# A change to a kernel

A Trainium2 kernel in raw Bass. Each change is traced through the code before it is run; then its result is given, and at the end why.

## The inputs

From the reference program:

~~~python
D_MODEL = 1024
BATCH = 1
SEQ = 256
DEPTH = 2
DEC_BATCH = 8
DEC_SEQ = 8
PAST_LEN = 2048
PAGE_SIZE = 128
D_MIX = 2 * D_MODEL
HG_WIDTH = D_MIX // 2
HG_KDIM = 128
HG_HEADS = HG_WIDTH // HG_KDIM
HG_VDIM = HG_WIDTH // HG_HEADS
HG_CHUNK = 32
LB_FLOOR = 1e-30
M_DINNER = D_MIX - HG_WIDTH
M_HEADDIM = 64
M_HEADS = M_DINNER // M_HEADDIM
M_DSTATE = 128
M_GROUPS = 2
CONV_W = 4
CONV_DIM = M_DINNER + 2 * M_GROUPS * M_DSTATE
M_CHUNK = 64
DT_MIN = 0.001
DT_MAX = 0.1
D_FF = 2816
EPS = 1e-6
PROJ_SIZES = (HG_HEADS * HG_KDIM, HG_HEADS * HG_KDIM, HG_HEADS * HG_VDIM, HG_HEADS * HG_VDIM, M_DINNER, CONV_DIM, M_HEADS)
D_PROJ = sum(PROJ_SIZES)
PROJ_SPLITS = tuple(int(s) for s in np.cumsum(PROJ_SIZES)[:-1])
kernel_name = "hymba_hgrn2_mamba2_macaron_step"
_drawn_inputs = setup_inputs
def setup_inputs(seed: int = 0) -> dict:
    key = jax.random.key(seed)
    ks = jax.random.split(key, 24)
    f32 = jnp.float32
    def nrm(k, shape, fan):
        return jax.random.normal(k, shape, f32) * (fan ** -0.5)
    def gauss(k, shape, s=1.0):
        return jax.random.normal(k, shape, f32) * s
    dt = jnp.exp(jax.random.uniform(ks[9], (DEPTH, M_HEADS), f32) * (math.log(DT_MAX) - math.log(DT_MIN)) + math.log(DT_MIN))
    return {
        "x_prompt": gauss(ks[0], (BATCH, SEQ, D_MODEL)),
        "x_sample": gauss(ks[1], (DEC_BATCH, DEC_SEQ, D_MODEL)),
        "state_hgrn": gauss(ks[2], (DEPTH, DEC_BATCH, HG_HEADS, HG_KDIM, HG_VDIM), 0.5),
        "state_ssm": gauss(ks[3], (DEPTH, DEC_BATCH, M_HEADS, M_HEADDIM, M_DSTATE), 0.5),
        "state_conv": gauss(ks[4], (DEPTH, DEC_BATCH, CONV_W - 1, CONV_DIM)),
        "w_in": nrm(ks[5], (DEPTH, D_MODEL, D_PROJ), D_MODEL),
        "hg_lb_logits": gauss(ks[6], (DEPTH, HG_HEADS * HG_KDIM)),
        "conv_w": nrm(ks[7], (DEPTH, CONV_W, CONV_DIM), CONV_W),
        "conv_b": gauss(ks[8], (DEPTH, CONV_DIM), 0.02),
        "dt_bias": dt + jnp.log(-jnp.expm1(-dt)),
        "a_log": jnp.log(jax.random.uniform(ks[10], (DEPTH, M_HEADS), f32, minval=1.0, maxval=16.0)),
        "d_skip": 1.0 + gauss(ks[11], (DEPTH, M_HEADS), 0.1),
        "hg_norm_w": 1.0 + gauss(ks[12], (DEPTH, HG_WIDTH), 0.05),
        "ssm_norm_w": 1.0 + gauss(ks[13], (DEPTH, M_DINNER), 0.05),
        "w_out": nrm(ks[14], (DEPTH, D_MIX, D_MODEL), D_MIX),
        "ffn1_w_gate": nrm(ks[15], (DEPTH, D_MODEL, D_FF), D_MODEL),
        "ffn1_w_up": nrm(ks[16], (DEPTH, D_MODEL, D_FF), D_MODEL),
        "ffn1_w_down": nrm(ks[17], (DEPTH, D_FF, D_MODEL), D_FF),
        "ffn2_w_gate": nrm(ks[18], (DEPTH, D_MODEL, D_FF), D_MODEL),
        "ffn2_w_up": nrm(ks[19], (DEPTH, D_MODEL, D_FF), D_MODEL),
        "ffn2_w_down": nrm(ks[20], (DEPTH, D_FF, D_MODEL), D_FF),
        "norm_gain": 1.0 + gauss(ks[21], (DEPTH, 6, D_MODEL), 0.05),
    }
def setup_inputs(seed=0):
    import zlib
    import numpy as np
    out = dict(_drawn_inputs(seed))
    spreads = {}
    factors = {}
    for name, (base, spread) in spreads.items():
        noise = np.random.default_rng([zlib.crc32(name.encode()), seed]).standard_normal(out[name].shape)
        drawn = base * np.exp(spread * noise) if base else spread * noise
        out[name] = __import__('jax').numpy.asarray(drawn.astype(out[name].dtype))
    for name, factor in factors.items():
        out[name] = (out[name] * factor).astype(out[name].dtype)
    return out
~~~

## The kernel

This version passes the check below. Parts that the changes do not touch are left out, as marked.

~~~python
from contextlib import ExitStack
import concourse.bass as bass
from concourse import mybir
F32 = mybir.dt.float32
F32R = mybir.dt.float32r
I32 = mybir.dt.int32
U8 = mybir.dt.uint8
ACT = mybir.ActivationFunctionType
ALU = mybir.AluOpType
ds = bass.ds
P = 128
LAYERS = 2
D = 1024
DT_ = D // P
SEQ = 256
NB, SL = 8, 8
NS = NB * SL
T = SEQ + NS
FF = 2816
FT = FF // P
KD = 128
HH_ = 8
HG = 4
MH, HD = 16, 64
PAIRS = MH // 2
CT = 12
# ... lines 27 to 29 left out
XBW = PADP + NB * PADS
# ... lines 31 to 39 left out
U_IN = U_DOWN1 + FT // 2
U_OUT = U_IN + 26
U_UP2 = U_OUT + 8
U_DOWN2 = U_UP2 + FT
UNITS = U_DOWN2 + FT // 2
LEVELS = (1, 2, 4, 8, 16, 32, 64)
SLOT_HEADS = (2, 1, 1)
# ... lines 47 to 53 left out
TILES = ((0, 128), (128, 128), (256, 64))
TURNS = (0, 2, 1)
# ... lines 56 to 60 left out
    def __init__(self, ctx, nc, name, per_layer, before=0):
        self.sem = ctx.enter_context(nc.semaphore(name))
        self.per_layer, self.before = per_layer, before
    def after(self, l, n):
        return l * self.per_layer + (n + self.before)
# ... lines 66 to 68 left out
def build(nc, a, o, ctx):
    base = (nc.sbuf_base + 31) // 32 * 32
    top = nc.sbuf_usable_end
    def place(name, shape, dtype, at):
        size = 4 if dtype in (F32, F32R, I32) else 1
        n = size
        for s in shape[1:]:
            n *= s
        assert at + n <= top, (name, at + n, top)
        return nc.alloc_sbuf_tensor_at(name, shape, dtype, offset=at), (at + n + 31) // 32 * 32
# ... lines 79 to 84 left out
    at_hh = at
# ... lines 86 to 108 left out
    DTR, _ = place("DTR", [MH, T], F32, at_cumt)
# ... lines 110 to 137 left out
    YROW, _ = place("YROW", [P, 3, D], F32, at_sg)
# ... lines 139 to 142 left out
    PRE1, _ = place("PRE1", [P, HG, T], F32, at_hh + 8 * T * 4)
    KF1, _ = place("KF1", [P, HG, T], F32, at_hh + 12 * T * 4)
    QF1, _ = place("QF1", [P, HG, T], F32, at_hl + 8 * T * 4)
    VF1, _ = place("VF1", [P, HG, T], F32, at_hl + 12 * T * 4)
    GO1, _ = place("GO1", [P, HG, T], F32, at_hl + 4 * T * 4)
# ... lines 148 to 150 left out
    SQO, _ = place("SQO", [P, HG, T], F32, at_w)
    FS, _ = place("FS", [P, HG, T], F32, at_w)
    RTO, _ = place("RTO", [P, T], F32, at_w + HG * T * 4)
    QM, _ = place("QM", [P, 2, HG, P], F32, e)
    VF0, e = place("VF0", [P, HG, T], F32, e)
    PROJ = ((PRE0, KF0, QF0, VF0, GO0), (PRE1, KF1, QF1, VF1, GO1))
# ... lines 157 to 164 left out
    tail = 16 * T * 4
# ... lines 166 to 173 left out
    ACC0, _ = place("ACC0", [P, 4, XBW], F32, at_acc)
    ACC1, ea = place("ACC1", [P, 4, XBW], F32, at_apr)
    ACC2, ea = place("ACC2", [P, 4, XBW], F32, ea)
    assert ea <= at_ktok
# ... lines 178 to 180 left out
    XC, e = place("XC", [P, CT, T], F32, e)
    Z, _ = place("Z", [P, PAIRS, T], F32, at_hl + 8 * T * 4)
    at_dtx = e
    DTX, e = place("DTX", [P, 3, MH * HD], F32, e)
    BTOK, ebt = place("BTOK", [P, 3, 2 * P], F32, e)
    GM, em = place("GM", [P, 3, 2, P], F32, at_hh + tail + NB * KD * 4)
    assert em <= at_hl
    CROW, ec = place("CROW", [NB * 3 * 4, CT * P // 4], F32, at_hh + tail + (NB + HG) * KD * 4)
    assert ec <= at_hl
    CS, _ = place("CS", [P, CT, 27], F32, at_ktok)
    SIN2, e6 = place("SIN2", [P, NB, KD], F32, at_acc)
    WXB, e6 = place("WXB", [P, MH * HD], F32, e6)
    assert e6 <= at_acc + 2 * 4 * XBW * 4
# ... lines 194 to 200 stand in the diff
    ST, _ = place("ST", [P, 2, 2, 2, P], F32, ebt)
    STS, e7 = place("STS", [NS, 2, 2, NS], F32, e6)
    DEC, e7 = place("DEC", [P, 2, NB], F32, e7)
    ECX, e7 = place("ECX", [P, 2, MH], F32, e7)
    assert e7 <= at_acc + 2 * 4 * XBW * 4
    YX, e4 = place("YX", [P, 2, 2, HD], F32, at_xh)
# ... lines 207 to 214 stand in the diff
    def gain(l, i, k):
        return PALL[:, l, C_GAIN + 8 * i + k:C_GAIN + 8 * i + k + 1]
    def col(c):
        return PAR[:, c:c + 1]
    def sig(name, per_layer=0, before=0):
        return Signal(ctx, nc, name, per_layer, before)
# ... lines 221 to 233 left out
    unit_done = sig("unit_done", UNITS, 2)
# ... lines 235 to 273 left out
    hs_stored = tuple(sig(f"hs_stored{s}", 2 * 16 * n, 16) for s, n in enumerate(SLOT_HEADS))
# ... lines 275 to 301 left out
    rem_ready = sig("rem_ready", 3)
# ... lines 303 to 308 left out
    z_ready = sig("z_ready", 4)
    acc_ready = sig("acc_ready", CT)
    tap_ready = sig("tap_ready", 3 * CT)
    xc_ready = sig("xc_ready", 6)
    cs_ready = sig("cs_ready", 2)
    csturn_ready = sig("csturn_ready", 1)
    co_ready = sig("co_ready", 1)
    co_stored = sig("co_stored", 32)
# ... lines 317 to 323 stand in the diff
    ht1p_ready = sig("ht1p_ready", 1)
    ht1_ready = sig("ht1_ready", 1)
    span_ready = sig("span_ready", 2 * PAIRS)
    seg_ready = sig("seg_ready", PAIRS)
    e_ready = sig("e_ready", 4 * PAIRS)
    st_ready = sig("st_ready", 2 * PAIRS)
    ms_in = tuple(sig(f"ms_in{s}", 16 * n) for s, n in enumerate((3, 3, 2)))
    ms_stored = tuple(sig(f"ms_stored{s}", 16 * n, 16) for s, n in enumerate((3, 3, 2)))
# ... lines 332 to 334 left out
    cm_ready = sig("cm_ready", 3)
# ... lines 336 to 358 left out
    def unit(u0, i=None, step=2):
        if i is None:
            return u0 % 2, u0, u0 // 2
        return u0 % 2, i * step + u0, i * (step // 2) + u0 // 2
    @block.sync
    def _(sp):
        sp.dma_start(XROW[:, 0:2, :], a["x_prompt"][0].rearrange("(n p) d -> p n d", p=P)).then_inc(x_rows_in.sem, 16)
        sp.dma_start(XROW[0:NS, 2, :], a["x_sample"].rearrange("b t d -> (b t) d")).then_inc(x_rows_in.sem, 16)
        def fetch_columns(l, w, u, c0):
            slot, n, _ = u
# ... lines 369 to 371 left out
        def fetch_rows(l, w, u, r0):
            slot, n, _ = u
            sp.wait_ge(lo_ready.sem, lo_ready.after(l, n) + (1 - 2))
            src = w[ds(l, 1), ds(r0, 256), :].rearrange("o (k p) c -> p (o k) c", p=P)
            sp.dma_start(RAW[:, slot, :].rearrange("p (k c) -> p k c", c=D), src).then_inc(raw_landed[slot].sem, 16)
# ... lines 377 to 396 left out
        for l in range(LAYERS):
            ffn(l, U_UP1, U_DOWN1, "ffn1_w_gate", "ffn1_w_up", "ffn1_w_down")
            for g in range(2):
                for c, c0 in enumerate((COL_F, COL_Q, COL_V, COL_GO)):
                    for s in range(2):
                        fetch_columns(l, a["w_in"], unit(U_IN + 2 * c + s, g, 8), g * 512 + (c0 + 256 * s))
            for first, n, c0 in ((U_IN + 16, 3, COL_X), (U_IN + 22, 2, COL_Z)):
                for i in range(n):
                    for s in range(2):
                        fetch_columns(l, a["w_in"], unit(first + s, i), i * 512 + (c0 + 256 * s))
            for s in hs_stored:
# ... lines 408 to 422 stand in the diff
            ffn(l, U_UP2, U_DOWN2, "ffn2_w_gate", "ffn2_w_up", "ffn2_w_down")
        for c in range(4):
            d = slice(2 * P * c, 2 * P * c + 2 * P)
            sp.wait_ge(yout_ready.sem, 2 * c + 2)
            sp.dma_start(o["y_prompt"][0, :, d].rearrange("(n p) d -> p n d", p=P), YROW[:, 0:2, d]).then_inc(y_stored.sem, 16)
            sp.dma_start(o["y_sample"].rearrange("b t d -> (b t) d")[:, d], YROW[0:NS, 2, d]).then_inc(y_stored.sem, 16)
        sp.wait_ge(y_stored.sem, 128)
    @block.gpsimd
    def _(pool):
        nc.gpsimd.iota(IT[:], pattern=[[1, P]], base=0, channel_multiplier=0).then_inc(iota_done.sem, 1)
        nc.gpsimd.iota(IS[:], pattern=[[0, P]], base=0, channel_multiplier=1).then_inc(iota_done.sem, 1)
        nc.gpsimd.iota(IBK[:], pattern=[[-SL, NB]], base=0, channel_multiplier=1).then_inc(iota_done.sem, 1)
        def blocked(src, n):
            return (src.rearrange("p (o v) -> p o v", o=1).broadcast_to([NS, NB // 2, n]),
                    BLK4[:].rearrange("p (b o) -> p b o", o=1).broadcast_to([NS, NB // 2, n]))
        def parted_queries(l, g):
# ... lines 439 to 441 left out
            for r in range(2):
                c = slice(SL * r, SL * r + SL)
                nc.gpsimd.tensor_copy(
                    QM[:, r].rearrange("p h (j c) -> p h j c", c=32)[:, :, :, c],
                    W[:, 0, :, SEQ:T].rearrange("p h (j c) -> p h j c", c=2 * SL)[:, :, :, c]).then_inc(qm_ready.sem, 1)
        def hgrn(l, g):
            if g == 0:
                pool.wait_ge(unit_done.sem, unit_done.after(l, U_IN + 1))
# ... lines 450 to 456 left out
            for h in range(HG):
# ... lines 458 to 470 left out
                nc.gpsimd.tensor_tensor(
                    s[:], s[:],
                    PROJ[g][0][:, h, SEQ + SL - 1:T:SL].rearrange("p (b o) -> p b o", o=1).broadcast_to([P, NB, KD]),
                    ALU.mult).then_inc(decayed.sem, 1)
        def blocked_keys(g):
            nc.gpsimd.tensor_tensor(
                BMK[:], BTOK[0:NS, 2, g * P:(g + 1) * P].rearrange("p (o v) -> p o v", o=1).broadcast_to([NS, NB // 2, P]),
                BLK4[:].rearrange("p (b o) -> p b o", o=1).broadcast_to([NS, NB // 2, P]), ALU.mult).then_inc(bmk_ready.sem, 1)
        def mamba(l):
            pool.wait_ge(xb_ready.sem, xb_ready.after(l, 12))
            pool.wait_ge(upd_ready.sem, upd_ready.after(l, 8))
            nc.gpsimd.tensor_tensor(CS[:, :, 0:3], XB[:, :, SEQ:PADP],
                                    ONES[:, 0:1].rearrange("p (a b) -> p a b", a=1).broadcast_to([P, CT, 3]),
                                    ALU.mult).then_inc(cs_ready.sem, 1)
# ... lines 485 to 492 stand in the diff
                nc.gpsimd.tensor_tensor(
                    WX[0:tn, n, :].rearrange("p (h d) -> p h d", d=HD),
# ... lines 495 to 512 stand in the diff
                s = SIN[i % 3]
                nc.gpsimd.tensor_tensor(
                    s[:], s[:],
                    DEC[:, i % 2].rearrange("p (b o) -> p b o", o=1).broadcast_to([P, NB, P]),
                    ALU.mult).then_inc(sdecayed.sem, 1)
                if i == 3:
                    pool.wait_ge(supd_ready.sem, supd_ready.after(l, 4))
                    blocked_keys(1)
# ... lines 521 to 537 left out
    def _(act):
        def copy(out, in_, scale=1.0):
            return nc.scalar.activation(out, in_, ACT.Copy, scale=scale)
        def split_hi(l, u):
            slot, n, k = u
            act.wait_ge(raw_landed[slot].sem, raw_landed[slot].after(l, k * 16 + 16))
            act.wait_ge(unit_done.sem, unit_done.after(l, n) + (1 - 2))
            copy(WH[:, slot, :], RAW[:, slot, :]).then_inc(hi_ready.sem, 1)
        def ahead(u):
            return u[0], u[1] + 2, u[2] + 1
# ... lines 548 to 560 left out
        for s in (s2_stored, *hs_stored, *ms_stored, *sp_stored):
            copy(FREE[:], EPST[:]).then_inc(s.sem, 16)
            act.wait_ge(s.sem, 16)
        for n in (0, 2):
            t0, tn = TILES[n]
# ... lines 566 to 580 left out
        def pre_norm(l, i):
# ... lines 582 to 591 left out
            if i == 1:
                for c in range(4):
                    act.wait_ge(xn_ready.sem, xn_ready.after(l, 2 * c + 2))
                    copy(XH[:, 2 * c:2 * c + 2], XN[:, 2 * c:2 * c + 2]).then_inc(xh_ready.sem, 1)
        def post_norm(l, i, last_unit):
            nc.scalar.preload_act_table_set("natural_log_exp_and_others")
            for m in range(DT_):
                if m < DT_ - 1:
                    act.wait_ge(bank_done.sem, bank_done.after(l, 7 * i + m + 1))
                else:
                    act.wait_ge(unit_done.sem, unit_done.after(l, last_unit + 1))
# ... lines 603 to 608 left out
        def ffn(l, f, up, down):
            def pair(j, par, gate, up_):
                act.wait_ge(unit_done.sem, unit_done.after(l, gate[1]) + 1)
                split_hi(l, ahead(gate))
                act.wait_ge(gr_ready.sem, gr_ready.after(l, j) + 1)
                nc.scalar.activation(SG[:, par], SG[:, par], ACT.Silu).then_inc(sg_ready.sem, 1)
                split_hi(l, ahead(up_))
                act.wait_ge(h_ready.sem, h_ready.after(l, j) + 1)
                copy(HH[:, ds(j * 2 - 22 * f, 2), :], HF[:, par]).then_inc(hh_ready.sem, 1)
# ... lines 618 to 620 left out
            act.wait_ge(unit_done.sem, unit_done.after(l, up + 20) + 1)
            split_hi(l, unit(up + 22))
            act.wait_ge(gr_ready.sem, gr_ready.after(l, 11 * f + 11))
            nc.scalar.activation(SG[:, 0], SG[:, 0], ACT.Silu).then_inc(sg_ready.sem, 1)
            split_hi(l, unit(up + 23))
            act.wait_ge(h_ready.sem, h_ready.after(l, 11 * f + 11))
            copy(HH[:, 20:22, :], HF[:, 0]).then_inc(hh_ready.sem, 1)
# ... lines 628 to 635 left out
        def hgrn_state_in(l, g, h):
            s = h % 3
            act.wait_ge(hs_stored[s].sem, hs_stored[s].after(l, 16 * (g * SLOT_HEADS[s] + h // 3)))
# ... lines 639 to 641 left out
        def projected(l, g, c):
            u = unit(U_IN + 8 * g + c)
            act.wait_ge(unit_done.sem, unit_done.after(l, u[1]) + 1)
# ... lines 645 to 657 left out
            elif c < 4:
                copy(qf[:, h], ps, QSCALE).then_inc(q_ready.sem, 1)
            elif c < 6:
                copy(vf[:, h], ps).then_inc(v_ready.sem, 1)
            else:
                nc.scalar.activation(go[:, h], ps, ACT.Silu).then_inc(go_ready.sem, 1)
        def conv_input(l, j):
            u = unit(U_IN + 16 + j)
            act.wait_ge(unit_done.sem, unit_done.after(l, u[1]) + 1)
# ... lines 667 to 669 left out
            copy(XB[:, 2 * j:2 * j + 2, CW - 1:PADP], PS[:, 6:8, 0:SEQ]).then_inc(xb_ready.sem, 1)
            copy(XB[:, 2 * j:2 * j + 2, PADP:].rearrange("p c (b j) -> p c b j", j=PADS)[:, :, :, CW - 1:],
                 PS[:, 6:8, SEQ:T].rearrange("p c (b j) -> p c b j", j=SL)).then_inc(xb_ready.sem, 1)
        def values(l, g):
            for j, n in enumerate(TURNS):
                tn = TILES[n][1]
                act.wait_ge(vturn_ready.sem, vturn_ready.after(l, g * 3 + j + 1))
                copy(VTOK[0:tn, n, :], PS[0:tn, 4 + j % 2, :]).then_inc(vtok_ready.sem, 1)
        def newest_tap(l, q):
# ... lines 679 to 682 left out
            for c in range(4):
                k = 4 * q + c
                nc.scalar.activation(ACC[q][:, c, 0:CVW], XB[:, k, CW - 1:XBW], ACT.Identity, bias=col(C_CB + k),
                                     scale=col(C_CW + 3 * CT + k)).then_inc(acc_ready.sem, 1)
        def conv_silu(l, q):
            act.wait_ge(tap_ready.sem, tap_ready.after(l, 12 * q + 12))
            nc.scalar.activation(XC[:, 4 * q:4 * q + 4, 0:SEQ], ACC[q][:, :, 0:SEQ], ACT.Silu).then_inc(xc_ready.sem, 1)
            nc.scalar.activation(
                XC[:, 4 * q:4 * q + 4, SEQ:].rearrange("p c (b j) -> p c b j", j=SL),
                ACC[q][:, :, PADP:].rearrange("p c (b j) -> p c b j", j=PADS)[:, :, :, 0:SL], ACT.Silu).then_inc(xc_ready.sem, 1)
        def gate(l, j):
            u = unit(U_IN + 22 + j)
            act.wait_ge(unit_done.sem, unit_done.after(l, u[1]) + 1)
            split_hi(l, ahead(u))
            b = 4 if j == 1 else 6
            nc.scalar.activation(Z[:, 2 * j:2 * j + 2, :], PS[:, b:b + 2, 0:T], ACT.Silu).then_inc(z_ready.sem, 1)
        def hgrn(l, g):
# ... lines 700 to 710 left out
            if g == 1:
                act.wait_ge(cturn_ready.sem, cturn_ready.after(l, 1))
                for c in range(3):
                    copy(XB[:, c::3, PADP:].rearrange("p q (b j) -> p q b j", j=PADS)[:, :, :, 0:CW - 1],
                         PS[:, 5, c * 96:(c + 1) * 96].rearrange("p (b j q) -> p q b j", b=NB, q=4)).then_inc(pads_ready.sem, 1)
            for j, n in enumerate(TURNS):
                tn = TILES[n][1]
                act.wait_ge(kturn_ready.sem, kturn_ready.after(l, g * 3 + j + 1))
                copy(KTOK[0:tn, n, :], PS[0:tn, j, :]).then_inc(ktok_ready.sem, 1)
# ... lines 720 to 722 left out
            copy(S1[:], PS[:, 4, :].rearrange("p (h v) -> p h v", v=KD)).then_inc(s1_ready.sem, 1)
# ... lines 724 to 726 left out
            for h in range(HG):
# ... lines 728 to 735 left out
                act.dma_start(o["hgrn_sample"][ds(l, 1), :, ds(g * 4 + h, 1)].rearrange("o b h k v -> k (o b h) v"),
                              HSIN[g][h % 3][:]).then_inc(hs_stored[h % 3].sem, 16)
# ... lines 738 to 748 left out
            if g == 1:
                act.wait_ge(hs_stored[2].sem, hs_stored[2].after(l, 16))
            copy(HH[:, 4 * g:4 * g + 4, :], SQO[:]).then_inc(ohh_ready.sem, 1)
# ... lines 752 to 764 left out
        def mamba(l):
            act.wait_ge(ohl_ready.sem, ohl_ready.after(l, 2))
            conv_silu(l, 0)
            gate(l, 1)
            act.wait_ge(remp_ready.sem, remp_ready.after(l, 1))
            for k, (r, n) in enumerate(ROWS):
                nc.scalar.activation(REM[r, n], PS[r, 1, 0:48].rearrange("p (n h) -> p n h", h=MH)[:, n], ACT.Exp).then_inc(rem_ready.sem, 1)
            nc.scalar.activation(REM[:, 3], PS[:, 1, 48:64], ACT.Exp).then_inc(rem_ready.sem, 1)
            nc.scalar.activation(ECX[:], PS[:, 1, 80:144].rearrange("p (n c) -> p n c", c=32)[:, :, 0:MH], ACT.Exp).then_inc(ecx_ready.sem, 1)
            for r in (slice(0, MH), slice(32, 32 + MH)):
                copy(CUMT[r, :], PS[r, 0, 0:T]).then_inc(cum_ready.sem, 1)
            for r, n in ROWS:
                copy(CUMS[r, n], PS[r, 1, 64:112].rearrange("p (n h) -> p n h", h=MH)[:, n]).then_inc(cum_ready.sem, 1)
            conv_silu(l, 1)
            gate(l, 2)
            act.wait_ge(xc_ready.sem, xc_ready.after(l, 4))
            conv_silu(l, 2)
            act.wait_ge(hs_stored[2].sem, hs_stored[2].after(l, 32))
            act.wait_ge(csturn_ready.sem, csturn_ready.after(l, 1))
            copy(CO[:].rearrange("p (b c) -> p b c", b=3), PS[0:27, 0:3, :]).then_inc(co_ready.sem, 1)
# ... lines 785 to 791 stand in the diff
                                     ).then_inc(e_ready.sem, 1)
                act.wait_ge(span_ready.sem, span_ready.after(l, 2 * i + 2))
                nc.scalar.activation(STS[:, i % 2].rearrange("p h t -> p (h t)"), STS[:, i % 2].rearrange("p h t -> p (h t)"), ACT.Exp
                                     ).then_inc(e_ready.sem, 1)
                if i > 1:
                    act.wait_ge(sdecayed.sem, sdecayed.after(l, i - 1))
# ... lines 798 to 810 stand in the diff
                if i:
                    act.wait_ge(yx_raw.sem, yx_raw.after(l, i))
                copy(HTS[:].rearrange("p (c b) n -> p c (b n)", c=2), PS[:, 6:8, :]).then_inc(hts_ready.sem, 1)
                act.wait_ge(yx_raw.sem, yx_raw.after(l, i + 1))
                if i:
                    act.wait_ge(y_ready.sem, y_ready.after(l, i))
                for s in range(2):
                    for h in range(2):
                        c = P * s + HD * h
                        copy(YX[:, s, h], PS[:, 1, c:c + HD], ECX[:, s, 2 * i + h:2 * i + h + 1]).then_inc(yx_ready.sem, 1)
                act.wait_ge(sp_stored[i % 2].sem, sp_stored[i % 2].after(l, i // 2 * 16))
# ... lines 822 to 827 stand in the diff
                nc.scalar.activation(SQS[:, 4 * g:4 * g + 4], Z[:, 4 * g:4 * g + 4], ACT.Square).then_inc(sqs_ready.sem, 1)
            split_hi(l, unit(U_OUT + 2))
            split_hi(l, unit(U_OUT + 3))
            act.wait_ge(sstat_ready.sem, sstat_ready.after(l, 1))
# ... lines 832 to 837 left out
            for c in range(4):
                act.wait_ge(ysn_ready.sem, ysn_ready.after(l, 2 * c + 2))
                copy(HH[:, 8 + 2 * c:10 + 2 * c, :], Z[:, 2 * c:2 * c + 2]).then_inc(yh_ready.sem, 1)
# ... lines 841 to 843 left out
            with act.Fori(0, 2) as i:
                split_hi(l, unit(U_OUT + 4, i))
                split_hi(l, unit(U_OUT + 5, i))
# ... lines 847 to 866 left out
        for c in range(4):
            d = slice(2 * P * c, 2 * P * c + 2 * P)
            act.wait_ge(yout_turned.sem, c + 1)
            copy(YROW[:, 0:2, d], PS[:, 2 * c, :].rearrange("p (n d) -> p n d", n=2)).then_inc(yout_ready.sem, 1)
            copy(YROW[0:NS, 2, d], PS[0:NS, 2 * c + 1, 0:2 * P]).then_inc(yout_ready.sem, 1)
    @block.vector
    def _(dve):
        V = nc.vector
        def split_lo(l, u):
            slot, n, _ = u
            dve.wait_ge(hi_ready.sem, hi_ready.after(l, n) + 1)
            V.tensor_tensor(WL[:, slot, :], RAW[:, slot, :], WH[:, slot, :].bitcast(F32), ALU.subtract).then_inc(lo_ready.sem, 1)
        def ahead(u):
            return u[0], u[1] + 2, u[2] + 1
# ... lines 881 to 899 left out
        V.scalar_tensor_tensor(TRI8[:], FIX[0:NS, 0:NS], 8.0, TRI[0:NS, 0:NS], ALU.is_lt, ALU.mult).then_inc(const_step.sem, 1)
        V.scalar_tensor_tensor(USTR8[:], FIX[0:NS, 0:NS], 8.0, USTR[0:NS, 0:NS], ALU.is_lt, ALU.mult).then_inc(const_step.sem, 1)
# ... lines 902 to 904 left out
        V.tensor_copy(TRI8P[:].rearrange("p (j c) -> p j c", c=32)[:, :, 0:2 * SL],
                      TRI8[:].rearrange("p (j c) -> p j c", c=2 * SL)).then_inc(tri8p_step.sem, 1)
# ... lines 907 to 912 left out
        V.tensor_scalar(FB[:, 1], IBK[:], float(SL), None, ALU.is_ge).then_inc(const_step.sem, 1)
# ... lines 914 to 919 left out
        t0, tn = TILES[1]
# ... lines 921 to 1007 left out
        def ffn(l, f, up, down):
            def pair(j, par, hl, gate, up_):
                dve.wait_ge(rinv_ready.sem, rinv_ready.after(l, 4 * f + 1))
                dve.wait_ge(unit_done.sem, unit_done.after(l, gate[1]) + 1)
# ... lines 1012 to 1016 left out
                dve.wait_ge(unit_done.sem, unit_done.after(l, up_[1]) + 1)
# ... lines 1018 to 1050 left out
        def decays(l, g):
            pre, kf = PROJ[g][0:2]
            dve.wait_ge(fsig_ready.sem, fsig_ready.after(l, g * 4 + 2))
            for h in range(HG):
                w = [col(g * 4 + (b + h)) for b in (C_OML, C_LBF)]
                V.tensor_scalar(pre[:, h], pre[:, h], w[0], w[1], ALU.mult, ALU.add).then_inc(fk_ready.sem, 1)
                V.tensor_scalar(kf[:, h], kf[:, h], w[0], None, ALU.mult).then_inc(fk_ready.sem, 1)
        def older_tap(l, q, j):
            for c in range(4):
# ... lines 1060 to 1065 left out
                V.scalar_tensor_tensor(acc, XB[:, k, j:j + CVW], col(C_CW + CT * j + k), acc, ALU.mult, ALU.add).then_inc(tap_ready.sem, 1)
# ... lines 1067 to 1074 left out
        def hgrn(l, g):
            PRE, KF, QF, _, GO = PROJ[g]
# ... lines 1077 to 1082 left out
            for i, m in enumerate(LEVELS, 1):
                w1, w2 = halves(W[:, i % 2], m)
                k1, _ = halves(KF[:], m)
                _, q2 = halves(QF[:], m)
                s1, _ = halves(SUF[:], m)
# ... lines 1088 to 1174 left out
        def spans(l, i):
# ... lines 1176 to 1180 left out
            for n, (t0, tn) in enumerate(TILES):
                for h in range(2):
                    q = V.tensor_scalar(ST[:, i % 2, n, h] if n < 2 else STS[:, i % 2, h], PS[0:tn, 4 + h, t0:t0 + tn],
                                        CUMS[0:tn, n, 2 * i + h:2 * i + h + 1], 0.0, ALU.subtract, ALU.min)
                if n:
                    q.then_inc(span_ready.sem, 1)
        def mamba(l):
            for q in (1, 2):
                for j in range(3):
# ... lines 1190 to 1196 stand in the diff
                b = 3 if j == 1 else 0
                V.tensor_tensor(DTX[0:tn, n, :].rearrange("p (h d) -> p h d", d=HD),
# ... lines 1199 to 1207 stand in the diff
                g = i // 4
                dve.wait_ge(e_ready.sem, e_ready.after(l, 4 * i + 1))
                s = ST[:, i % 2]
                V.tensor_tensor(s, s, GM[:, 0:2, g:g + 1, :].broadcast_to([P, 2, 2, P]), ALU.mult).then_inc(st_ready.sem, 1)
                dve.wait_ge(e_ready.sem, e_ready.after(l, 4 * i + 2))
                s = STS[:, i % 2]
                V.tensor_tensor(s, s, GM[0:NS, 2, g:g + 1, 0:NS].broadcast_to([NS, 2, NS]), ALU.mult).then_inc(st_ready.sem, 1)
            weigh(0)
            for i in range(PAIRS):
                if i + 1 < PAIRS:
                    spans(l, i + 1)
                dve.wait_ge(sdecayed.sem, sdecayed.after(l, i + 1))
                dve.wait_ge(supd_ready.sem, supd_ready.after(l, i + 1))
                s = SIN[i % 3][:].rearrange("p (c b) n -> p c (b n)", c=2)
# ... lines 1222 to 1227 stand in the diff
            dve.wait_ge(ydone.sem, ydone.after(l, PAIRS))
            for g in range(2):
                V.tensor_tensor(Z[:, 4 * g:4 * g + 4], XC[:, 4 * g:4 * g + 4], Z[:, 4 * g:4 * g + 4], ALU.mult).then_inc(yz_ready.sem, 1)
            for g in range(2):
# ... lines 1232 to 1237 left out
            split_lo(l, unit(U_OUT + 2))
            split_lo(l, unit(U_OUT + 3))
            dve.wait_ge(srinv_ready.sem, srinv_ready.after(l, 1))
            for k in range(PAIRS):
                V.scalar_tensor_tensor(Z[:, k], Z[:, k], col(C_SSN + k), SQS[:, k // 4], ALU.mult, ALU.mult).then_inc(ysn_ready.sem, 1)
            for c in range(4):
                dve.wait_ge(yh_ready.sem, yh_ready.after(l, c + 1))
                V.tensor_tensor(HL[:, 8 + 2 * c:10 + 2 * c, :], Z[:, 2 * c:2 * c + 2], HH[:, 8 + 2 * c:10 + 2 * c, :].bitcast(F32),
# ... lines 1246 to 1280 left out
    def _(pe):
        pe.wait_ge(consts_done.sem, 1)
        pe.wait_ge(x_rows_in.sem, 32)
        for n, (t0, tn) in enumerate(TILES):
# ... lines 1285 to 1295 left out
        for _ in range(2):
            pe.matmul(PS[:, 5, 0:8], ONES[:], ONES[:, 0:8], start=True, stop=True).then_inc(unit_done.sem, 1)
# ... lines 1298 to 1302 left out
        def by_columns(l, u, banks, hi=XH, lo=XL):
            slot, n, _ = u
            pe.wait_ge(lo_ready.sem, lo_ready.after(l, n) + 1)
            for s, b in enumerate(banks):
                for k in range(DT_):
                    q = dense(PS[:, b, 0:T], slot, k * 256 + s * P, hi[:, k], lo[:, k], k == 0, k == DT_ - 1)
            q.then_inc(unit_done.sem, 1)
        def by_arrival(l, u, banks, i):
            slot, n, _ = u
# ... lines 1312 to 1323 left out
            q.then_inc(unit_done.sem, 1)
        def half_unit(l, u, bank, s):
            slot, n, _ = u
            pe.wait_ge(lo_ready.sem, lo_ready.after(l, n) + 1)
            for k in range(DT_):
                q = dense(PS[:, bank, 0:T], slot, k * 256 + s * P, XH[:, k], XL[:, k], k == 0, k == DT_ - 1)
            if s:
                q.then_inc(unit_done.sem, 1)
        def by_rows(l, u, k, first=False):
            slot, n, _ = u
# ... lines 1334 to 1339 left out
            q.then_inc(unit_done.sem, 1)
        def by_rows_last(l, u, k):
            slot, n, _ = u
            pe.wait_ge(lo_ready.sem, lo_ready.after(l, n) + 1)
            for m in range(DT_):
                for kk in range(2):
                    q = dense(PS[:, m, 0:T], slot, kk * D + m * P, HH[:, k + kk, :], HL[:, k + kk, :], False, kk == 1)
                q.then_inc((bank_done if m < DT_ - 1 else unit_done).sem, 1)
# ... lines 1348 to 1385 left out
        def turn(src, n, bank, sem):
            t0, tn = TILES[n]
# ... lines 1388 to 1518 left out
        def mamba(l):
# ... lines 1520 to 1528 left out
            for n, (t0, tn) in enumerate(TILES):
                tri = TRI if n < 2 else TRI8
                pe.matmul(PS[0:tn, 1, (4 + n) * MH:(5 + n) * MH], tri[:], AT[0:tn, n, :], start=True, stop=True)
                for r in range(2):
                    q = pe.matmul(PS[32 * r:32 * r + MH, 0, t0:t0 + tn], AT[0:tn, n, :], tri[:], start=True, stop=True)
            q = pe.matmul(PS[:, 1, 7 * MH:8 * MH], TRI8P[:], AT[0:NS, 2, :], start=True, stop=True)
            q.then_inc(remp_ready.sem, 1)
            def running_sums(i):
                if i:
                    pe.wait_ge(span_ready.sem, span_ready.after(l, 2 * i))
                    pe.wait_ge(e_ready.sem, e_ready.after(l, 4 * i))
                for h in range(2):
                    r = slice(32 * h, 32 * h + MH)
# ... lines 1542 to 1544 left out
            pe.wait_ge(z_ready.sem, z_ready.after(l, 1))
            by_columns(l, unit(U_IN + 24), (6, 7))
            pe.wait_ge(cum_ready.sem, cum_ready.after(l, 4))
            pe.wait_ge(cs_ready.sem, cs_ready.after(l, 2))
            for c in range(CT):
                q = pe.transpose(PS[0:27, c // 4, (c % 4) * P:(c % 4 + 1) * P], CS[:, c, :], IDENT[:])
            q.then_inc(csturn_ready.sem, 1)
# ... lines 1552 to 1588 stand in the diff
                pe.wait_ge(ms_in[i % 3].sem, ms_in[i % 3].after(l, (i // 3 + 1) * 16))
                if i:
                    pe.wait_ge(hts_ready.sem, hts_ready.after(l, i))
                for b in range(NB):
# ... lines 1593 to 1597 left out
                for b in range(2):
                    r = slice(32 * b, 32 * b + 32)
                    q = pe.matmul(PS[:, 2 + b, :], WX[r, 2, cc], BMK[r].rearrange("p b n -> p (b n)"), start=True, stop=True)
# ... lines 1601 to 1603 left out
                else:
                    pe.wait_ge(ht1_ready.sem, ht1_ready.after(l, 1))
                    pe.wait_ge(wx_ready.sem, wx_ready.after(l, 4))
# ... lines 1607 to 1612 left out
                if i == 0:
                    pe.wait_ge(cm_ready.sem, cm_ready.after(l, 3))
# ... lines 1615 to 1685 left out
~~~

## The check

Each version is built for the chip and then run in the instruction-level simulator with its race detector on. The run must end, and the outputs must be finite and agree with the reference within bounds. A version can fail by a data race, a semaphore race, a deadlock, NaN or inf, wrong values, a read of memory that it has not written, or a refusal by the build. The simulator fills memory that was never written with NaN and refuses most reads of bytes that still belong to an earlier tile.

## Change 1, to the kernel above

~~~diff
--- before.py
+++ after.py
@@ -194,7 +194,10 @@
     SIN = (SIN0, SIN1, SIN2)
     HSIN2 = [place(f"HSIN2{g}", [P, NB, KD], F32, at_hh + (4, 12)[g] * T * 4)[0] for g in range(2)]
     HSIN = [(SIN0, SIN1, s) for s in HSIN2]
-    CO, _ = place("CO", [27, CT * P], F32, at_hh + 8 * T * 4)
+    CO, eco = place("CO", [27, CT * P], F32, at_hh + 8 * T * 4)
+    CM, eco = place("CM", [P, 2, 2, P], F32, eco)
+    BMK, eco = place("BMK", [NS, NB // 2, P], F32, eco)
+    assert eco <= at_hh + tail
     WX, e3 = place("WX", [P, 3, MH * HD], F32, at_xb)
     HT1, e3 = place("HT1", [P, MH * HD], F32, e3)
     assert e3 <= at_xb + CT * XBW * 4
@@ -207,8 +210,6 @@
     SP, e4 = place("SP", [P, 2, P], F32, e4)
     assert e4 <= at_xl
     HTS, e5 = place("HTS", [P, NB, P], F32, at_xl)
-    BMK, e5 = place("BMK", [NS, NB // 2, P], F32, e5)
-    CM, e5 = place("CM", [P, 2, 2, P], F32, e5)
     assert e5 <= at_hh
     SQS, _ = place("SQS", [P, PAIRS, T], F32, at_xb)
     PS = ctx.enter_context(nc.psum_tensor("PS", [P, 8, 512], F32))
@@ -317,7 +318,7 @@
     xturn_ready = sig("xturn_ready", 3)
     dtx_ready = sig("dtx_ready", 3)
     btok_ready = sig("btok_ready", 3)
-    g_ready = sig("g_ready", 3)
+    g_ready = sig("g_ready", 2)
     gm_ready = sig("gm_ready", 3)
     wx_ready = sig("wx_ready", 4)
     bmk_ready = sig("bmk_ready", 2)
@@ -408,15 +409,16 @@
                 sp.wait_ge(s.sem, s.after(l, s.per_layer))
             ssm_state_in(l, 0)
             ssm_state_in(l, 1)
-            for i in range(2):
-                fetch_rows(l, a["w_out"], unit(U_OUT, i), i * 512)
-                fetch_rows(l, a["w_out"], unit(U_OUT + 1, i), i * 512 + 256)
+            for i in range(3):
+                fetch_rows(l, a["w_out"], unit(U_OUT + i), i * 256)
             sp.wait_ge(xc_ready.sem, xc_ready.after(l, 2))
             ssm_state_in(l, 2)
             for i in range(PAIRS):
                 ssm_states_out(l, i)
                 if i + 3 < PAIRS:
                     ssm_state_in(l, i + 3)
+                if i == 4:
+                    fetch_rows(l, a["w_out"], unit(U_OUT + 3), 3 * 256)
             for i in range(2):
                 fetch_rows(l, a["w_out"], unit(U_OUT + 4, i), i * 512 + 1024)
                 fetch_rows(l, a["w_out"], unit(U_OUT + 5, i), i * 512 + 1280)
@@ -485,8 +487,16 @@
             nc.gpsimd.tensor_copy(
                 CS[:, :, 3:27].rearrange("p c (b j) -> p c b j", j=3),
                 XB[:, :, PADP:].rearrange("p c (b j) -> p c b j", j=PADS)[:, :, :, SL:]).then_inc(cs_ready.sem, 1)
+            pool.wait_ge(hs_stored[2].sem, hs_stored[2].after(l, 32))
+            nc.gpsimd.memset(CM[:], 0.0).then_inc(cm_ready.sem, 1)
+            pool.wait_ge(cm_ready.sem, cm_ready.after(l, 1))
             pool.wait_ge(rem_ready.sem, rem_ready.after(l, 3))
             pool.wait_ge(xc_ready.sem, xc_ready.after(l, 6))
+            for r in range(2):
+                c = slice(SL * r, SL * r + SL)
+                nc.gpsimd.tensor_copy(
+                    CM[:, :, r].rearrange("p g (j c) -> p g j c", c=32)[:, :, :, c],
+                    XC[:, 10:12, SEQ:T].rearrange("p g (j c) -> p g j c", c=2 * SL)[:, :, :, c]).then_inc(cm_ready.sem, 1)
             for j, n in enumerate(TURNS):
                 tn = TILES[n][1]
                 pool.wait_ge(dtx_ready.sem, dtx_ready.after(l, j + 1))
@@ -495,18 +505,12 @@
                     DTX[0:tn, n, :].rearrange("p (h d) -> p h d", d=HD),
                     REM[0:tn, n, :].rearrange("p (h o) -> p h o", o=1).broadcast_to([tn, MH, HD]),
                     ALU.mult).then_inc(wx_ready.sem, 1)
+                if j == 1:
+                    pool.wait_ge(btok_ready.sem, btok_ready.after(l, 2))
+                    blocked_keys(0)
             nc.gpsimd.tensor_tensor(
                 WXB[:].rearrange("p (h d) -> p h d", d=HD), DTX[:, 0, :].rearrange("p (h d) -> p h d", d=HD),
                 REM[:, 3, :].rearrange("p (h o) -> p h o", o=1).broadcast_to([P, MH, HD]), ALU.mult).then_inc(wx_ready.sem, 1)
-            nc.gpsimd.memset(CM[:], 0.0).then_inc(cm_ready.sem, 1)
-            pool.wait_ge(cm_ready.sem, cm_ready.after(l, 1))
-            for r in range(2):
-                c = slice(SL * r, SL * r + SL)
-                nc.gpsimd.tensor_copy(
-                    CM[:, :, r].rearrange("p g (j c) -> p g j c", c=32)[:, :, :, c],
-                    XC[:, 10:12, SEQ:T].rearrange("p g (j c) -> p g j c", c=2 * SL)[:, :, :, c]).then_inc(cm_ready.sem, 1)
-            pool.wait_ge(btok_ready.sem, btok_ready.after(l, 3))
-            blocked_keys(0)
             for i in range(PAIRS):
                 pool.wait_ge(hts_turned.sem, hts_turned.after(l, i + 1))
                 pool.wait_ge(e_ready.sem, e_ready.after(l, 4 * i + 4))
@@ -785,7 +789,6 @@
             act.wait_ge(co_ready.sem, co_ready.after(l, 1))
             act.dma_start(o["conv_prompt"][ds(l, 1), 0].rearrange("o j c -> (o j) c"), CO[0:3, :]).then_inc(co_stored.sem, 16)
             act.dma_start(o["conv_sample"][ds(l, 1)].rearrange("o b j c -> (o b j) c"), CO[3:27, :]).then_inc(co_stored.sem, 16)
-            gate(l, 3)
             def decays(i):
                 act.wait_ge(span_ready.sem, span_ready.after(l, 2 * i + 1))
                 nc.scalar.activation(ST[:, i % 2].rearrange("p n h t -> p (n h t)"), ST[:, i % 2].rearrange("p n h t -> p (n h t)"), ACT.Exp
@@ -798,13 +801,22 @@
                 for h in range(2):
                     r = slice(HD * h, HD * h + HD)
                     nc.scalar.activation(DEC[r, i % 2], PS[r, 4 + h, SEQ + SL - 1:T:SL], ACT.Exp).then_inc(e_ready.sem, 1)
-            decays(0)
-            for j, n in enumerate(TURNS):
+            def tokens(j):
+                n = TURNS[j]
                 tn = TILES[n][1]
                 act.wait_ge(xturn_ready.sem, xturn_ready.after(l, j + 1))
                 copy(BTOK[0:tn, n, :], PS[0:tn, 5 if j == 1 else 2, 0:2 * P]).then_inc(btok_ready.sem, 1)
+            decays(0)
+            tokens(0)
+            nc.scalar.preload_act_table_set("silu_and_others")
+            last_gate = unit(U_IN + 25)
+            act.wait_ge(unit_done.sem, unit_done.after(l, last_gate[1]) + 1)
+            nc.scalar.activation(Z[:, 6:8, :], PS[:, 6:8, 0:T], ACT.Silu).then_inc(z_ready.sem, 1)
+            tokens(1)
+            tokens(2)
             act.wait_ge(ht1p_ready.sem, ht1p_ready.after(l, 1))
-            copy(HT1[:].rearrange("p (g c) -> p g c", g=2), PS[:, 0:2, :]).then_inc(ht1_ready.sem, 1)
+            copy(HT1[:].rearrange("p (g c) -> p g c", g=2), PS[:, 4:6, :]).then_inc(ht1_ready.sem, 1)
+            nc.scalar.preload_act_table_set("exp_and_others")
             act.wait_ge(ecx_ready.sem, ecx_ready.after(l, 1))
             for i in range(PAIRS):
                 act.wait_ge(hts_turned.sem, hts_turned.after(l, i + 1))
@@ -822,6 +834,8 @@
                 copy(SP[:, i % 2], PS[:, 1, 2 * P:3 * P]).then_inc(spn_ready.sem, 1)
                 if i + 1 < PAIRS:
                     decays(i + 1)
+                if i == 1:
+                    split_hi(l, ahead(last_gate))
             nc.scalar.preload_act_table_set("natural_log_exp_and_others")
             for g in range(2):
                 act.wait_ge(yz_ready.sem, yz_ready.after(l, g + 1))
@@ -1190,7 +1204,6 @@
                     older_tap(l, q, j)
                 split_lo(l, ahead(unit(U_IN + 22 + q)))
             spans(l, 0)
-            split_lo(l, ahead(unit(U_IN + 25)))
             for j, n in enumerate(TURNS):
                 tn = TILES[n][1]
                 dve.wait_ge(xturn_ready.sem, xturn_ready.after(l, j + 1))
@@ -1199,9 +1212,12 @@
                                 PS[0:tn, b:b + 2, :].rearrange("p b (h d) -> p (b h) d", d=HD),
                                 DTT[0:tn, n, :].rearrange("p (h o) -> p h o", o=1).broadcast_to([tn, MH, HD]),
                                 ALU.mult).then_inc(dtx_ready.sem, 1)
-                dve.wait_ge(g_ready.sem, g_ready.after(l, j + 1))
+            for j, n in enumerate(TURNS):
+                tn = TILES[n][1]
+                dve.wait_ge(g_ready.sem, g_ready.after(l, 2 if j == 2 else 1))
                 tri = TRI if n < 2 else TRI8
-                V.tensor_tensor(GM[0:tn, n, :, 0:tn], PS[0:tn, 6 + j % 2, 0:2 * P].rearrange("p (g t) -> p g t", g=2)[:, :, 0:tn],
+                b, c = ((6, 0), (6, 2 * P), (7, 0))[j]
+                V.tensor_tensor(GM[0:tn, n, :, 0:tn], PS[0:tn, b, c:c + 2 * P].rearrange("p (g t) -> p g t", g=2)[:, :, 0:tn],
                                 tri[:].rearrange("p (o t) -> p o t", o=1).broadcast_to([tn, 2, tn]), ALU.mult).then_inc(gm_ready.sem, 1)
             dve.wait_ge(gm_ready.sem, gm_ready.after(l, 3))
             def weigh(i):
@@ -1222,6 +1238,8 @@
                 V.tensor_tensor(s, s, PS[:, 2:4, :], ALU.add).then_inc(ssm_new.sem, 1)
                 if i + 1 < PAIRS:
                     weigh(i + 1)
+                if i == 3:
+                    split_lo(l, ahead(unit(U_IN + 25)))
                 dve.wait_ge(y_ready.sem, y_ready.after(l, i + 1))
                 V.scalar_tensor_tensor(XC[:, i], XC[:, i], col(C_DSK + i), PS[:, 0, 0:T], ALU.mult, ALU.add).then_inc(ydone.sem, 1)
             dve.wait_ge(z_ready.sem, z_ready.after(l, 4))
@@ -1552,37 +1570,42 @@
             pe.wait_ge(z_ready.sem, z_ready.after(l, 2))
             running_sums(0)
             pe.wait_ge(z_ready.sem, z_ready.after(l, 3))
-            by_columns(l, unit(U_IN + 25), (6, 7))
-            pe.wait_ge(co_ready.sem, co_ready.after(l, 1))
-            pe.wait_ge(xc_ready.sem, xc_ready.after(l, 6))
-            pe.wait_ge(z_ready.sem, z_ready.after(l, 4))
-            pe.wait_ge(rem_ready.sem, rem_ready.after(l, 3))
-            for j, n in enumerate(TURNS):
-                t0, tn = TILES[n]
+            def turned(j):
+                t0, tn = TILES[TURNS[j]]
                 b, bb = (3, 5) if j == 1 else (0, 2)
-                if j == 1:
-                    pe.wait_ge(span_ready.sem, span_ready.after(l, 2))
-                    pe.wait_ge(e_ready.sem, e_ready.after(l, 4))
-                if j == 2:
-                    pe.wait_ge(dtx_ready.sem, dtx_ready.after(l, 1))
-                    pe.wait_ge(btok_ready.sem, btok_ready.after(l, 1))
-                    pe.wait_ge(gm_ready.sem, gm_ready.after(l, 1))
                 for k in range(10):
                     c = (k % 4) * P
                     q = pe.transpose(PS[0:tn, (b + k // 4) if k < 8 else bb, c:c + P], XC[:, k, t0:t0 + tn], IDENT[:])
                 q.then_inc(xturn_ready.sem, 1)
+            half_unit(l, unit(U_IN + 25), 6, 0)
+            pe.wait_ge(co_ready.sem, co_ready.after(l, 1))
+            pe.wait_ge(xc_ready.sem, xc_ready.after(l, 6))
+            turned(0)
+            half_unit(l, unit(U_IN + 25), 7, 1)
+            pe.wait_ge(span_ready.sem, span_ready.after(l, 2))
+            pe.wait_ge(e_ready.sem, e_ready.after(l, 4))
+            turned(1)
+            pe.wait_ge(dtx_ready.sem, dtx_ready.after(l, 1))
+            pe.wait_ge(btok_ready.sem, btok_ready.after(l, 1))
+            turned(2)
+            pe.wait_ge(z_ready.sem, z_ready.after(l, 4))
+            for j, n in enumerate(TURNS):
+                t0, tn = TILES[n]
+                b, c = ((6, 0), (6, 2 * P), (7, 0))[j]
                 for g in range(2):
-                    q = pe.matmul(PS[0:tn, 6 + j % 2, g * P:g * P + tn], XC[:, 8 + g, t0:t0 + tn], XC[:, 10 + g, t0:t0 + tn],
+                    q = pe.matmul(PS[0:tn, b, c + g * P:c + g * P + tn], XC[:, 8 + g, t0:t0 + tn], XC[:, 10 + g, t0:t0 + tn],
                                   start=True, stop=True)
-                q.then_inc(g_ready.sem, 1)
+                if j:
+                    q.then_inc(g_ready.sem, 1)
             pe.wait_ge(wx_ready.sem, wx_ready.after(l, 1))
-            pe.wait_ge(dtx_ready.sem, dtx_ready.after(l, 3))
+            pe.wait_ge(dtx_ready.sem, dtx_ready.after(l, 2))
+            pe.wait_ge(btok_ready.sem, btok_ready.after(l, 2))
             for g in range(2):
-                q = pe.matmul(PS[:, g, :], BTOK[:, 0, g * P:(g + 1) * P], WX[:, 0, g * 512:(g + 1) * 512], start=True, stop=True)
+                q = pe.matmul(PS[:, 4 + g, :], BTOK[:, 0, g * P:(g + 1) * P], WX[:, 0, g * 512:(g + 1) * 512], start=True, stop=True)
             q.then_inc(ht1p_ready.sem, 1)
             pe.wait_ge(gm_ready.sem, gm_ready.after(l, 3))
             pe.wait_ge(btok_ready.sem, btok_ready.after(l, 3))
-            pe.wait_ge(wx_ready.sem, wx_ready.after(l, 3))
+            pe.wait_ge(dtx_ready.sem, dtx_ready.after(l, 3))
             for i in range(PAIRS):
                 g = i // 4
                 cc = slice(i * P, (i + 1) * P)
~~~

### Trace

1. Hunks in order.
- CO keeps its start; CM and BMK move from behind HTS to behind CO.
- `g_ready` goes from 3 to 2 per layer.
- SP fetches units U_OUT..U_OUT+2 early and U_OUT+3 at pair 4.
- Pool: the CM memset and copies move ahead of WX; `blocked_keys(0)` moves to j == 1.
- ACT: `gate(l, 3)` is opened up, with Z written after `tokens(0)`, HT1 read from banks 4,5, two table preloads added, and `split_hi` of U_OUT+1 after pair 1.
- DVE: the DTX loop is separated from the GM loop, GM reads banks 6,6,7, and `split_lo` of U_OUT+1 moves to pair 3.
- PE: unit 25 is cut into two halves around `turned(0)`; G products go to banks 6,6,7; the ht1p product goes to banks 4,5; several waits change.

2. Space. T = 320, so CO starts at 8*320*4 = 10240 past `at_hh`. CO is 1536*4 = 6144, ending at 16384. CM is 2*2*128*4 = 2048, ending at 18432. BMK is 4*128*4 = 2048, ending at 20480. `tail` = 16*320*4 = 20480. The assert holds with equality, and all sizes are multiples of 32.

3. Who owns those bytes when CM is cleared? HSIN2[1] covers 12*T*4 = 15360 to 19456, so CM (16384 to 18432) lies wholly inside it. Pool waits `hs_stored[2].after(l, 32)`, which is both slot-2 stores of the layer. KF1 shares this range, but the state load into HSIN2[1] had already replaced it. CO ends where CM begins, so the CO stores are untouched.

4. BMK spills past HSIN2[1], over 19456 to 20480, the end of KF1. It is written after `xc_ready` 6 and `btok_ready` 2, hence after PE issued and completed `turned(1)`, and after DVE reached DTX. All of HGRN on those queues is behind that.

5. Later overwrite: HH[:, 8:16] is exactly 10240 to 20480, written by ACT under `ysn_ready`. That follows `ydone` 8, hence `y_ready` 8 from PE, which issues after every CM and BMK product. MATMULs complete in program order. No overlap remains.

6. CM counts: memset gives 1, the two copies 2 and 3. Pool waits for 1 before copying, and PE waits for 3 at i == 0. XC[:, 10:12] is covered by `xc_ready` 6 above the copies.

7. Unit 25. `half_unit` writes bank 6, then bank 7, and only s == 1 increments `unit_done`. Banks 6,7 were last read by gate 2, closed by `z_ready` 3. XH and XL are read longer now: could HTS, YX or SP overwrite them? They are written after `hts_turned`, in the pairs, later on PE. DTX and BTOK may now be written during half 1; their neighbours in the same chain, XC and ST, already were written before unit 25 ended. The chain's start is left out, but nothing printed puts XH or XL within it.

8. `turned(0)` writes banks 0,1,2. The removed waits were `z_ready` 4 and `rem_ready` 3. Bank 1's REM, ECX and CUMS reads precede the CO copy on ACT, a strict FIFO engine, and PE waits `co_ready` 1. So the dropped `rem_ready` wait was redundant for PE; Pool keeps its own for REM.

9. `turned(1)` writes banks 3,4,5. Running sums in 4,5 were read by spans (`span_ready` 2) and DEC (`e_ready` 4); both are waited for. `turned(2)` writes 0,1,2 after `dtx_ready` 1 and `btok_ready` 1, the readers of 0,1 and of 2.

10. G products: j0 goes to bank 6 columns 0 to 255, j1 to bank 6 columns 256 to 511, j2 to bank 7, all after `z_ready` 4. Does j1's start damage j0? The Trainium skill's PSUM page says the flag clears bits over the bank, not data, and nothing accumulates here. DVE must not read bank 6 while j1 is written: the first increment comes at j == 1, and DVE waits for 1, 1, then 2. Indices agree: n = 0, 2, 1 on both sides. The total is 2, matching `per_layer`.

11. The ht1p product overwrites 4,5. Bank 4 was read by DTX j = 1 (`dtx_ready` 2) and bank 5 by tokens(1) (`btok_ready` 2); both waited. Its operands BTOK[:,0] and WX[:,0] have btok 1 and wx 1. ACT then reads banks 4,5. Does `running_sums(1)` write them too soon? It waits only span 2 and e 4, both already true. Its call is left out; the printed `else` branch waits `ht1_ready` 1 in pair 0. The hidden gaps before it hold five and three lines, which the transpose, its increment, the bank and BMK waits and the `supd_ready` increment would fill. The call seems to sit after the wait, though the line is unseen.

12. Pair 0 entry. Banks 0,1 are free by `dtx_ready` 3, bank 2 by `btok_ready` 3, bank 3 by dtx, banks 6,7 by `gm_ready` 3. PE no longer waits wx 3 here. WX[r, 2] is Pool's j == 1 product, issued before `blocked_keys(0)`; each Q7 core works in order, so `bmk_ready` 1 means it is complete. The bmk wait itself is left out. WX[:,1] and WXB come after `wx_ready` 4.

13. Deadlock through the weight queue. RAW for unit n waits for lo of n-2. U_OUT waits lo 24, U_OUT+1 lo 25, U_OUT+2 lo of U_OUT, done by DVE after the q = 2 taps, which need ACC from ACT and no state 2. U_OUT+1: hi after ACT pair 1 with `unit_done` of 25 met; lo at DVE pair 3. SP fetches U_OUT+3 after the states-out of pair 4, past DVE pair 3, and state 7 is requested before it. Rows 0, 256, 512, 768 and the slots agree with the old `unit(U_OUT, i)` values. No circle forms.

14. ACT against PE. tokens(0) needs xturn 1; the silu needs `unit_done` 25, which PE reaches without ACT beyond `co_ready`. tokens(1) needs `turned(1)`, which needs decays(0), already issued. tokens(2) needs btok 1 and dtx 1. `ht1p_ready` needs z 4, wx 1, dtx 2, btok 2; Pool reaches wx 1 from dtx 1 and REM. blocked_keys(0) needs btok 2. All proceed.

15. Tables. `exp_and_others` is a set the Trainium skill names; `silu_and_others` it does not list, so a small build risk stays. Copy is in every set.

16. Weighing: no fault is found. The riskiest new access is ht1p in banks 4,5 against `running_sums(1)`, closed by `pe.wait_ge(ht1_ready.sem, ht1_ready.after(l, 1))` if the hidden call follows it. Next is CM inside HSIN2[1], closed by the `hs_stored[2]` wait. The forecast is a pass.

Verdict before the run: it passes the check (chance of passing: 80 in 100).

### Result

The version passed the check.

## Why change 1 passed

A near version deadlocked:

~~~text
DeadlockException: Deadlock detected!
simulate(): machine quiescent with 5 timeline(s) still parked — deadlock:
  Core 0: PE waits for SP, SP waits for DVE, DVE waits for PE.
  The program has branches, so an instruction said to be still to come may never run.
  Core 0: PE is stuck at I-7515 (EventSemaphore, just before kernel.py:1615): ms_in2 (Sem216) is 0 and must be >= 16. SP I-294 (DMACopy, kernel.py:388) would add 16, but comes 2 instructions after I-291, where SP is stuck; 3 more instructions would add to it.
[cut]
~~~

From that version to this one:

~~~diff
--- before.py
+++ after.py
@@ -410,7 +410,6 @@
             ssm_state_in(l, 0)
             ssm_state_in(l, 1)
-            for i in range(2):
-                fetch_rows(l, a["w_out"], unit(U_OUT, i), i * 512)
-                fetch_rows(l, a["w_out"], unit(U_OUT + 1, i), i * 512 + 256)
+            for i in range(3):
+                fetch_rows(l, a["w_out"], unit(U_OUT + i), i * 256)
             sp.wait_ge(xc_ready.sem, xc_ready.after(l, 2))
             ssm_state_in(l, 2)
@@ -419,4 +418,6 @@
                 if i + 3 < PAIRS:
                     ssm_state_in(l, i + 3)
+                if i == 4:
+                    fetch_rows(l, a["w_out"], unit(U_OUT + 3), 3 * 256)
             for i in range(2):
                 fetch_rows(l, a["w_out"], unit(U_OUT + 4, i), i * 512 + 1024)
~~~

The weak point is the row fetch of unit `U_OUT + 3`. `fetch_rows` waits `lo_ready.after(l, n) + (1 - 2)`, the low split of unit n-2, here `U_OUT + 1`. This change moves that split, `split_lo(l, ahead(unit(U_IN + 25)))`, into DVE's pair loop at `if i == 3`.

The near version fetched all four units ahead of `ssm_state_in(l, 2)`. SP then waited for DVE's pair 3, DVE needed PE's products for a pair it had not reached, and PE needed state 2, whose load stood behind SP's wait. The message gives this ring: PE is stuck with `ms_in2` at 0 where 16 is needed, and the DMACopy I-294 that would add 16 comes after I-291, where SP is stuck. It does not name SP's semaphore; likely it is `lo_ready`.

Here `for i in range(3)` stops at `U_OUT + 2`, which needs only the split of `U_OUT`, issued by DVE before `spans(l, 0)`. The fourth fetch stands under `if i == 4`, after the call of `ssm_states_out(l, 4)` and after `ssm_state_in(l, 7)`, so no state load waits behind it. The split it waits for is at DVE pair 3, which needs nothing from that fetch. The rule comes from the code: SP issues in order, so a blocked fetch holds every later load.

On a chip. No chip run of this version is shown, and a pass in the simulator leaves that open.

The trace in hindsight. Step 13 decided it: it traced each fetch to the split two units back, put `U_OUT+3` past DVE pair 3, and noted that state 7 is requested first. It did not spell out that a fourth fetch ahead of state 2 would close a ring, but its facts give that. Recounted, CO, CM and BMK end at 16384, 18432 and 20480, and the rows are 0, 256, 512, 768. Step 11 guessed where the hidden `running_sums(1)` call stands, step 12 left the BMK wait unseen, and step 7 took the start of the DTX chain on trust; the pass settles these for the simulator only. The build also accepted `silu_and_others`, the doubt in step 15.

To carry over. When a buffer-releasing step such as `split_lo` moves into a later loop trip, find every fetch on the in-order issuing queue that waits for it. Check that no load needed to reach that trip is queued behind the fetch.
